# A change to a kernel

A Trainium2 kernel in raw Bass. Each change is traced through the code before it is run; then its result is given, and at the end why.

## The inputs

From the reference program:

~~~python
D_MODEL = 2048
BATCH = 1
SEQ = 256
DEPTH = 1
BRANCH_W = D_MODEL // 2
N_BRANCH = 3
RW_HEAD = 64
RW_HEADS = BRANCH_W // RW_HEAD
RW_DECAY_RANK = 64
RW_AAA_RANK = 64
RW_LN_EPS = 64e-5
RW_COLS = 4 * BRANCH_W + RW_DECAY_RANK + RW_AAA_RANK
SSD_HEAD = 64
SSD_HEADS = BRANCH_W // SSD_HEAD
SSD_GROUPS = 4
SSD_STATE = 128
SSD_CONV = 4
SSD_CHUNK = 128
SSD_XBC = BRANCH_W + 2 * SSD_GROUPS * SSD_STATE
SSD_COLS = BRANCH_W + SSD_XBC + SSD_HEADS
SSD_NORM_EPS = 1e-5
SC_CONV = 3
SC_COLS = 4 * BRANCH_W
GATE_COLS = N_BRANCH * D_MODEL
IN_COLS = RW_COLS + SSD_COLS + SC_COLS + GATE_COLS
NORM_EPS = 1e-6
kernel_name = "hybrid_rwkv7_mamba2_shortconv_gated_merge"
_drawn_inputs = setup_inputs
def setup_inputs(seed: int = 0) -> dict:
    key = jax.random.key(seed)
    ks = jax.random.split(key, 24)
    f32 = jnp.float32
    nrm = lambda k, shape, s: jax.random.normal(k, shape, f32) * s
    dt0 = jnp.exp(jax.random.uniform(ks[14], (DEPTH, SSD_HEADS), f32) * (np.log(0.1) - np.log(0.001)) + np.log(0.001))
    return {
        'x': nrm(ks[0], (BATCH, SEQ, D_MODEL), 1.0),
        'norm_w': 1.0 + nrm(ks[1], (DEPTH, D_MODEL), 0.05),
        'w_in': nrm(ks[2], (DEPTH, D_MODEL, IN_COLS), D_MODEL ** -0.5),
        'rw_mu': jax.random.uniform(ks[3], (DEPTH, RW_COLS), f32),
        'rw_w0': jax.random.uniform(ks[4], (DEPTH, BRANCH_W), f32, -6.0, 1.0),
        'rw_w2': nrm(ks[5], (DEPTH, RW_DECAY_RANK, BRANCH_W), 0.5 * RW_DECAY_RANK ** -0.5),
        'rw_a0': nrm(ks[6], (DEPTH, BRANCH_W), 0.5),
        'rw_a2': nrm(ks[7], (DEPTH, RW_AAA_RANK, BRANCH_W), 0.5 * RW_AAA_RANK ** -0.5),
        'rw_kk': 0.85 + nrm(ks[8], (DEPTH, BRANCH_W), 0.05),
        'rw_ka': 1.0 + nrm(ks[9], (DEPTH, BRANCH_W), 0.05),
        'rw_rk': nrm(ks[10], (DEPTH, RW_HEADS, RW_HEAD), 0.1),
        'rw_ln_w': 1.0 + nrm(ks[11], (DEPTH, BRANCH_W), 0.05),
        'rw_ln_b': nrm(ks[12], (DEPTH, BRANCH_W), 0.01),
        'ssd_conv_w': nrm(ks[13], (DEPTH, SSD_CONV, SSD_XBC), SSD_CONV ** -0.5),
        'ssd_conv_b': nrm(ks[15], (DEPTH, SSD_XBC), 0.01),
        'ssd_dt_bias': dt0 + jnp.log(-jnp.expm1(-dt0)),
        'ssd_a_log': jnp.log(jax.random.uniform(ks[16], (DEPTH, SSD_HEADS), f32, 1.0, 16.0)),
        'ssd_d': 1.0 + nrm(ks[17], (DEPTH, SSD_HEADS), 0.1),
        'ssd_norm_w': 1.0 + nrm(ks[18], (DEPTH, BRANCH_W), 0.05),
        'sc_conv_w': nrm(ks[19], (DEPTH, SC_CONV, BRANCH_W), SC_CONV ** -0.5),
        'w_branch': nrm(ks[20], (DEPTH, N_BRANCH, BRANCH_W, D_MODEL), BRANCH_W ** -0.5),
        'w_out': nrm(ks[21], (DEPTH, D_MODEL, D_MODEL), D_MODEL ** -0.5),
        'final_norm_w': 1.0 + nrm(ks[22], (D_MODEL,), 0.05),
    }
def setup_inputs(seed=0):
    import zlib
    import numpy as np
    out = dict(_drawn_inputs(seed))
    spreads = {}
    factors = {'rw_w2': 8.0,
     'rw_kk': 28.144,
     'rw_ka': 4.437,
     'rw_ln_w': 5.436,
     'rw_ln_b': 41.175,
     'ssd_conv_b': 8.0,
     'ssd_d': 2.846,
     'ssd_norm_w': 3.939}
    for name, (base, spread) in spreads.items():
        noise = np.random.default_rng([zlib.crc32(name.encode()), seed]).standard_normal(out[name].shape)
        drawn = base * np.exp(spread * noise) if base else spread * noise
        out[name] = __import__('jax').numpy.asarray(drawn.astype(out[name].dtype))
    for name, factor in factors.items():
        out[name] = (out[name] * factor).astype(out[name].dtype)
    return out
~~~

## The kernel

This version passes the check below. Parts that the changes do not touch are left out, as marked.

~~~python
from contextlib import ExitStack
import numpy as np
import concourse.bass as bass
from concourse import mybir
F32 = mybir.dt.float32
F32R = mybir.dt.float32r
ALU = mybir.AluOpType
ACT = mybir.ActivationFunctionType
AX = mybir.AxisListType
P = 128
D = 2048
T = 256
W = 1024
KT = D // P
CT = W // P
NG, NS = 4, 128
RW0 = 0
RANKS = 4 * W
SSD0 = RANKS + 128
DT0 = SSD0 + 2 * W + 2 * NG * NS
SC0 = DT0 + 16
GATE0 = SC0 + 4 * W
EXP_M_HALF = float(np.exp(-0.5))
RING = 4
KC = 4
CW = 256
OW = 512
OUT_BANK = (2, 0, 2, 0)
X_BANK = (4, 5, 6, 7, 0, 1)
BLK = 16
CL = 64
NC = T // CL
CPB = P // CL
MU, W0, A0, KK, KA, RK, LNW, LNB, NW, SNW = 0, 33, 41, 49, 57, 65, 73, 81, 89, 105
ROWS0 = 113
CVW, CVB, SCW = 128, 192, 208
ROWS1 = 104
PRE_STRIPS = 7
PRE = PRE_STRIPS * 4
ITER = 20
LAST = 12
MAIN_END = PRE + 7 * ITER + LAST
GATES = 12
GATE_Q = 8
GATE_END = MAIN_END + 3 * 4 * GATES
CHUNKS = GATE_END + 8 * 4
PRE_TILES = 2 * PRE_STRIPS
ITER_TILES = 10
LAST_TILES = 6
MAIN_TILES = PRE_TILES + 7 * ITER_TILES + LAST_TILES
SLOTS = 2 * ITER
AHEAD = 2
ORDER = (1, 0, 2, 3)
V_P1 = 18
V_ST = V_P1 + 6
V_XT = V_ST + 1
V_VAR = V_ST + NC
def build_program(nc, x, norm_w, w_in, rw_mu, rw_w0, rw_w2, rw_a0, rw_a2, rw_kk, rw_ka, rw_rk, rw_ln_w, rw_ln_b,
# ... lines 59 to 61 left out
    with ctx:
        def sb(name, shape, dt=F32):
            return ctx.enter_context(nc.sbuf_tensor(name, shape, dt))
        def sem(name):
            return ctx.enter_context(nc.semaphore(name))
# ... lines 67 to 80 left out
        uw = work[:, 1024:1536].rearrange("p (q n) -> p q n", q=4)
        s4 = work[:, 2048:4096].rearrange("p (q n) -> p q n", q=4)
        bc = work[:, 0:2048].rearrange("p (j t) -> p j t", j=8)
        lots = sb("lots", [P, 44, T])
        def lot(a, n=1):
            return lots[:, a, :] if n == 1 else lots[:, a:a + n, :]
        def flat(a, n):
            return lots[:, a:a + n, :].rearrange("p a t -> p (a t)")
        sh = lot(0, 4)
        gg = lot(4, 2)
        kd = lot(14)
        qq = lot(4, 4)
        bd = lot(8)
        kk, k2, kh, bv = (lot(n) for n in range(9, 13))
        nm = flat(9, 2).rearrange("p (b c e n) -> p b c e n", b=2, e=2, c=CPB)
        dts = lots[0:16, 9:15, :]
        ksq, nrm, rin, bon = (lot(n) for n in range(13, 17))
        lshift = lot(15)
        prow = lot(16).rearrange("p (a c) -> p a c", a=2)
        kr = flat(17, 2).rearrange("p (b w t) -> p b w t", b=2, w=2)
        tanhs = lot(19, 2)
        xs2, xst = lot(19), lot(20).rearrange("p (b n) -> p b n", b=2)
        sga, ls, lp = lot(21, 2), lot(23), lot(24)
        seg = flat(21, 3).rearrange("p (e n) -> p e n", e=2)
        vt = lot(25).rearrange("p (b e n) -> p b e n", b=2, e=2)
        xx = flat(26, 2)
        xx4 = xx.rearrange("p (b a n) -> p b a n", b=2, a=4)
        yz = flat(26, 2).rearrange("p (q n) -> p q n", q=4)
        tx = lot(28).rearrange("p (q w n) -> p q w n", q=4, w=2)
        p1 = lot(29)[:, 0:P].rearrange("p (q n) -> p q n", q=4)
        yc, ysq = lot(29), lot(12)
        rdiag = lot(17).rearrange("p (b t) -> p b t", b=2)
# ... lines 113 to 145 left out
        restart = sb("restart", [P, T])
        eps3 = sb("eps3", [P, 4])
        lorat = sb("lorat", [P, 2, P])
        lr = sb("lr", [P, T])
        rowst = sb("rowst", [P, 24])
        pq = sb("pq", [P, 4, 1 + T])
        adt = sb("adt", [P, 2, P])
        ad = sb("ad", [P, 4, BLK])
        t64 = sb("t64", [P, 4, 64])
        zeros = sb("zeros", [P, 512])
        t1, g1 = (zeros[:, n * P:(n + 1) * P].rearrange("p (q n) -> p q n", q=4) for n in range(2))
        tb = sb("tb", [P, 4, 2, BLK])
        st = sb("st", [P, NC, 2, 64])
        scx = sb("scx", [P, 2 + T])
        xp = sb("xp", [P, 3 + T])
        scm = sb("scm", [P, NG, 384])
        dtc = sb("dtc", [16, 4])
        acs = sb("acs", [16, T])
        acb = sb("acb", [P, 2, T])
        dat = sb("dat", [P, 2, 2, 16])
        acs_d = nc.dram_tensor("acs_rows", (CT, 2 * T), F32, kind="Internal").ap()
        ps = ctx.enter_context(nc.psum_tensor("ps", [P, 8, 512], F32))
        A, B, C, E = (ps[:, n, :] for n in range(4, 8))
        def side(n):
            return slice(64 * n, 64 * n + 64)
        def quad(n):
            return slice(32 * n, 32 * n + 32)
        def block_at(copy, i, *function):
            return copy(t64[quad(i), :, 32 * (i % 2):32 * (i % 2) + 32].rearrange("p (e b) n -> p e b n", e=2),
                        ps[quad(i), 4:6, 0:64].rearrange("p e (b n) -> p e b n", b=2), *function)
        BANKS = (0, 2, 0, 0, 2)
# ... lines 177 to 183 left out
                (CVB, ssd_conv_b.rearrange(by_tile, c=P)),
                (SCW, sc_conv_w.rearrange("a k (r c) -> (a k r) c", c=P))]
        x_in, prm_in, lora_in, dtp_in, dsk_in = (sem(n) for n in ("x_in", "prm_in", "lora_in", "dtp_in", "dsk_in"))
        first_x_in = [sem(f"first_x_in{b}") for b in range(3)]
        raw_in = [sem(f"raw_in{n}") for n in range(RING)]
        hi_done, lo_done, chunk_used = sem("hi_done"), sem("lo_done"), sem("chunk_used")
        tile_done, tile_out, y_done = sem("tile_done"), sem("tile_out"), sem("y_done")
        names = """zeros_z f_sum z_ok pad_z const_z const_b const_m const_o prm_t prm_ok prm_d x_sq x_rt x_rs x_n x_tr h_hi h_lo ranks_sh lr_ok
            bc_s bc_th bc_ok sc_mm scm_ok dt_v dt_e dt_l dt_ae acs_ok
            dt_tr dat_ok shifted lora_mm tanh_wa sig_wa cum cum_prev exps kk_ok kk_sq kk_mm kk_max kk_rt kk_rin
            kh_ok ka_t k2_ok rk_ok rk_mm bon_ok bon_b bv_ok prod_ok tr_vk tr_kb vt_ok kdbd_ok score_mm score_ok adt_ok
            ad_ok n_in sol_p sol_r sol_tr t_in tx_ok p1_mm p1_ok d_mm t1_ok t64_ok
            xv_mm xv_ok g_mm g_ok h_mm h_ok uw_mm uw_ok yz_mm yz_ok z_in nm_mm
            nm_ok state_mm state_ok y_mm yc_ok ysq_ok var_mm var_rt ln_v g_th oa_ok sc_cx sc_s sc_b sc_f oc_hi oc_ok x_s x_th xs_ok z2_ok x_tr2 xst_ok
            acs_st acb_in seg_ok seg_e seg_g yb_mm ob_d ob_ok sq_ok gn_mm gn_rt gn_r gn_ok osp_hi osp_lo gy_ok
            mg_ok mt m_hi m_lo out_mm out_ok f_sq f_act f_rs f_ok f_hi stored"""
        s = {n: sem(n) for n in names.split()}
        block = ctx.enter_context(nc.Block())
        @block.sync
        def _(sp):
            sp.dma_start(xtok[:, 0, :], x[0, 0:P, :]).then_inc(first_x_in[0], 16)
            for r0, src in rows[6:]:
                sp.dma_start(prow[r0 % P:r0 % P + src.shape[0], r0 // P, :], src).then_inc(prm_in, 16)
            for h in range(2):
                half = slice(h * 1024, h * 1024 + 1024)
                sp.dma_start(xtok[:, 1, half], x[0, P:2 * P, half]).then_inc(first_x_in[1 + h], 16)
            def slot_free(c):
                sp.wait_ge(lo_done, c - (RING - 1))
            def strip(c, cols, widths=(P, P), first=False, quarters=range(4)):
                for q in quarters:
                    if not first:
                        slot_free(c + q)
                    for at, c0, w in ((0, cols[0], widths[0]), (P, cols[1], widths[1])):
                        src = w_in[0, q * KC * P:(q + 1) * KC * P, bass.ds(c0, w)].rearrange("(k p) c -> p k c", p=P)
                        sp.dma_start(raw[:, q, :, at:at + w], src).then_inc(raw_in[q], 16)
            def block_chunk(c, slot, src):
                slot_free(c)
                for k in (1, 0):
                    sp.dma_start(raw_o[:, slot, k, :], src(k)).then_inc(raw_in[slot], 16)
            def load_lora(j):
                sp.dma_start(lorat[0:64, 0, :], rw_w2[0, :, bass.ds(j * P, P)]).then_inc(lora_in, 16)
                sp.dma_start(lorat[64:128, 1, :], rw_a2[0, :, bass.ds(j * P, P)]).then_inc(lora_in, 16)
# ... lines 226 to 235 left out
            def load_acs(j):
                sp.dma_start(acb[:].rearrange("p e t -> p (e t)"), acs_d[bass.ds(j, 1), :].broadcast_to([P, 2 * T])
                             ).then_inc(s["acb_in"], 16)
            def main(j, last):
                c = PRE + j * ITER
                strip(c, (SSD0 + W + j * P, SSD0 + j * P))
                strip(c + 4, (SC0 + j * P, SC0 + W + j * P))
                cols = (SC0 + 2 * W + j * P, SC0 + 3 * W + j * P)
                for q in range(4):
                    if q % 2 == 0:
                        strip(c + 8, cols, quarters=range(q // 2, q // 2 + 1))
                        sp.wait_ge(s["ad_ok"], j * 2 + q // 2 + 1)
                    sp.dma_start(sol_n[8 * q:8 * q + 8, :, :], ad[:, q, :]).then_inc(s["n_in"], 16)
                strip(c + 8, cols, quarters=range(2, 4))
                if not last:
                    cols = (W + (j + 1) * P, (j + 1) * P)
                    strip(c + 12, cols, quarters=range(0, 1))
                sp.wait_ge(s["sol_tr"], j + 1)
                for q in range(2):
                    sp.dma_start(tb[:, q, :, :], sol_2[8 * q:8 * q + 8, :, :, :]).then_inc(s["t_in"], 16)
                if not last:
                    strip(c + 12, cols, quarters=range(1, 4))
                    sp.wait_ge(s["lora_mm"], j + 1)
                    load_lora(j + 1)
                    sp.wait_ge(s["seg_ok"], j + 1)
                    load_acs(j + 1)
                    strip(c + 16, (2 * W + (j + 1) * P, 3 * W + (j + 1) * P))
# ... lines 263 to 270 left out
                        def src(k):
                            if y < GATE_Q:
                                return w_in[0, (2 * y + k) * P:(2 * y + k + 1) * P, bass.ds(i * OW + (GATE0 + br * D), OW)]
                            kt = 2 * (y - GATE_Q) + k
                            return w_branch[0, br, kt * P:(kt + 1) * P, bass.ds(i * OW, OW)]
# ... lines 276 to 284 left out
            def store(b, lo, hi):
                sp.dma_start(out[0, b * P:(b + 1) * P, lo:hi], z[:, b, lo:hi]).then_inc(s["stored"], 16)
# ... lines 287 to 300 left out
        def _(pool):
            gp = nc.gpsimd
            for t, v in ((ident[:], 0.0), (mask4[:], 1.0), (m16s[:], 1.0), (m16b, 1.0), (head1[:], 1.0),
# ... lines 304 to 306 left out
                gp.memset(t, v)
            gp.memset(eps3[:, 2:3], 1e-5).then_inc(s["const_z"], 1)
            pool.wait_ge(s["const_z"], 1)
            gp.affine_select(out=ident[:], in_=ident[:], compare_op=ALU.not_equal, fill=1.0, base=0,
                             pattern=[[-1, P]], channel_multiplier=1)
# ... lines 312 to 318 left out
            gp.affine_select(out=h1, in_=h1, compare_op=ALU.is_ge, fill=0.0, base=0,
                             pattern=[[-64, 2], [0, 64]], channel_multiplier=1).then_inc(s["const_z"], 1)
            pool.wait_ge(s["const_z"], 2)
            for m, n in ((mask4[:, 0, :], CPB), (mask4[:, 1, :], CPB), (m16s[:], 8), (m16b, 8)):
                v = m.rearrange("p (b u) -> p b u", b=n)
                gp.affine_select(out=v, in_=v, compare_op=ALU.is_ge, fill=0.0, base=0,
                                 pattern=[[-(P // n), n], [0, P // n]], channel_multiplier=1).then_inc(s["const_b"], 1)
            pool.wait_ge(s["const_b"], 4)
            v16 = m16b.rearrange("p (b u) -> p b u", b=8)
            gp.affine_select(out=v16, in_=v16, compare_op=ALU.is_ge, fill=0.0, base=BLK - 1,
                             pattern=[[BLK, 8], [0, BLK]], channel_multiplier=-1)
            gp.affine_select(out=h1, in_=h1, compare_op=ALU.is_ge, fill=0.0, base=63,
                             pattern=[[64, 2], [0, 64]], channel_multiplier=-1)
            gp.memset(restart[:].rearrange("p (c u) -> p c u", u=CL)[:, :, 0:1], 0.0).then_inc(s["const_m"], 1)
            def kk_unit(j):
                pool.wait_ge(s["kk_ok"], j + 1)
                pool.wait_ge(s["kk_rin"], j + 1)
                gp.tensor_tensor(kh, kk, krin, ALU.mult).then_inc(s["kh_ok"], 1)
                pool.wait_ge(s["cum"], j + 1)
                gp.tensor_tensor(lp, ls, sga[:, 0, :], ALU.subtract).then_inc(s["cum_prev"], 1)
            def main(j, last):
                pool.wait_ge(s["kh_ok"], j + 1)
                gp.tensor_tensor(bv, kh, sga[:, 1, :], ALU.mult).then_inc(s["bv_ok"], 1)
                pool.wait_ge(tile_out, j * ITER_TILES + PRE_TILES + 6)
                gp.tensor_tensor(scx[:, 2:2 + T], scb[:, 1, :], scb[:, 2, :], ALU.mult).then_inc(s["sc_cx"], 1)
                if not last:
                    kk_unit(j + 1)
            pool.wait_ge(s["sc_mm"], NG)
            gp.memset(t64[:], 0.0).then_inc(s["pad_z"], 1)
            kk_unit(0)
            with gp.Fori(0, CT - 1) as j:
                main(j, False)
            main(CT - 1, True)
            pool.wait_ge(s["ob_ok"], CT)
            pool.wait_ge(s["oa_ok"], CT)
            for j in range(CT):
                last = gp.tensor_tensor(sqs[:, j, :], o[:, 1, j, :], o[:, 1, j, :], ALU.mult)
            last.then_inc(s["sq_ok"], 1)
        @block.scalar
        def _(act):
            sc = nc.scalar
            for r0, src in rows[:6]:
                act.dma_start(prow[r0 % P:r0 % P + src.shape[0], r0 // P, :], src).then_inc(prm_in, 16)
            act.wait_ge(s["const_z"], 1)
            sc.activation(rowst[:, 6:7], eps3[:, 0:1], ACT.Sqrt)
# ... lines 364 to 366 left out
            act.wait_ge(s["x_sq"], 1)
            sc.activation(rowst[:, 2:3], rowst[:, 0:1], ACT.Sqrt, scale=1.0 / D, bias=eps3[:, 0:1]).then_inc(s["x_rt"], 1)
            for h in range(2):
                act.wait_ge(first_x_in[1 + h], 16)
# ... lines 371 to 378 left out
            def split_hi(c, slot, use, width=CW, first=False):
                act.wait_ge(raw_in[slot], use * 32)
                if not first:
                    act.wait_ge(chunk_used, c - (RING - 1))
                sc.activation(whi[:, slot, :, 0:width], raw[:, slot, :, 0:width], ACT.Copy).then_inc(hi_done, 1)
# ... lines 384 to 388 left out
            def proj(strip, t, bank, dst):
                if t == 0:
                    act.wait_ge(tile_done, strip + 1)
                else:
                    act.wait_ge(chunk_used, strip * 4 + 4)
                return sc.activation(dst, ps[:, bank, 0:T], ACT.Copy)
            def shift_tile(j, a, t, bank, strip):
                w = ORDER[2 * a + t]
                proj(strip, t, bank + t, pq[:, w, 1:1 + T])
                sc.activation(qq[:, w, :], ps[:, bank + t, 0:T], ACT.Copy,
                              scale=omm[:, bass.ds(j + w * CT, 1)]).then_inc(tile_out, 1)
            def shift_pair(j, a, bank, strip):
                for t in range(2):
                    shift_tile(j, a, t, bank, strip)
# ... lines 403 to 409 left out
            def kk_scale(j):
                act.wait_ge(s["shifted"], j * 4 + 1)
                sc.activation(ksq, sh[:, 1, :], ACT.Square, scale=prm[:, bass.ds(j + KK, 1)]).then_inc(s["kk_sq"], 1)
                sc.activation(kk, sh[:, 1, :], ACT.Copy, scale=prm[:, bass.ds(j + KK, 1)]).then_inc(s["kk_ok"], 1)
            def kk_root(j):
                act.wait_ge(s["kk_max"], j + 1)
                sc.activation(knrm, ksq, ACT.Sqrt).then_inc(s["kk_rt"], 1)
            def half_logits(j):
                act.wait_ge(s["lora_mm"], j + 1)
                sc.activation(tanhs[:, 0, :], A[:, 0:T], ACT.Tanh, scale=0.5, bias=halfb[:, bass.ds(j, 1)])
                sc.activation(tanhs[:, 1, :], C[:, 0:T], ACT.Tanh, scale=0.5,
                              bias=halfb[:, bass.ds(j + CT, 1)]).then_inc(s["tanh_wa"], 1)
                act.wait_ge(s["tanh_wa"], j + 1)
                sc.activation(sga, tanhs, ACT.Identity, scale=0.5, bias=eps3[:, 3:4]).then_inc(s["sig_wa"], 1)
# ... lines 424 to 468 left out
            def gate_split(n, i, y):
                base = MAIN_END + n * 4 * GATES
                split_hi(base + i * GATES + y, (base + y) % RING, (base + y) // RING + 1 + i * (GATES // RING))
            def sigmoids(n, i, first=False):
                for b in range(2):
                    g = 8 * n + i * 2 + b
                    if b == 0:
                        act.wait_ge(tile_done, i + (4 * n + MAIN_TILES // 2 + 1))
                    else:
                        act.wait_ge(chunk_used, i * GATES + (MAIN_END + n * 4 * GATES + GATE_Q))
                    if not first:
                        act.wait_ge(s["gy_ok"], g - 1)
                    sc.activation(sgt[:, b, :], ps[:, 2 + b, :], ACT.Sigmoid).then_inc(tile_out, 1)
            def main(j, last):
# ... lines 483 to 485 left out
                def split(c):
                    split_hi(base + c, c % RING, PRE // RING + j * (ITER // RING) + c // RING + 1)
                for t in range(2 * (LAST + GATES) if last else SLOTS):
                    if t % 2 == 0 and t // 2 < nchunks and t != 24:
                        split(t // 2 + AHEAD)
                    if t >= 2 * nchunks:
                        y = t // 2 - nchunks
                        if t % 2 == 0:
                            gate_split(0, 0, y + AHEAD)
                        elif y == GATE_Q:
                            sigmoids(0, 0, first=True)
                    if t == 0:
                        act.wait_ge(s["cum"], j + 1)
                        sc.activation(gg[:, 0, :], ls, ACT.Exp, scale=-EXP_M_HALF)
                        sc.activation(gg[:, 1, :], ls, ACT.Exp, scale=EXP_M_HALF)
                        act.wait_ge(s["cum_prev"], j + 1)
                        sc.activation(lp, lp, ACT.Exp, scale=-EXP_M_HALF).then_inc(s["exps"], 1)
                        shift_pair(j, 1, BANKS[4], strip0 - 1)
                    if t == 26:
                        act.wait_ge(s["bon_ok"], j + 1)
                        sc.activation(bon, bon, ACT.Identity, bias=prm[:, bass.ds(j + LNB, 1)]).then_inc(s["bon_b"], 1)
                        act.wait_ge(s["shifted"], j * 4 + 4)
                        sc.activation(s2g, sh[:, 3, :], ACT.Tanh, scale=0.5).then_inc(s["g_th"], 1)
                    if t == 4:
                        act.wait_ge(s["tr_kb"], j + 1)
                        sc.activation(kdbd.rearrange("p b w n -> p b (w n)"), ps[:, 6:8, 0:T], ACT.Copy
                                      ).then_inc(s["kdbd_ok"], 1)
                    if t == 6:
                        act.wait_ge(s["tr_vk"], j + 1)
                        def by_head(src):
                            return src.rearrange("p e (b n) -> p e b n", b=2)
                        sc.activation(vt.rearrange("p b e n -> p e b n"), by_head(ps[:, 6:8, T:T + P]), ACT.Copy)
                        sc.activation(xx4[:, :, 0:4:3, :].rearrange("p b e n -> p e b n"), by_head(ps[:, 6:8, T + P:2 * T]),
                                      ACT.Copy).then_inc(s["vt_ok"], 1)
                    if t == 8:
                        proj(strip0, 0, BANKS[0], xp[:, 3:3 + T]).then_inc(tile_out, 1)
                        proj(strip0, 1, BANKS[0] + 1, zp[:, 0, :])
                        sc.activation(zp[:, 1, :], ps[:, BANKS[0] + 1, 0:T], ACT.Tanh, scale=0.5).then_inc(tile_out, 1)
                    if t == 10:
                        act.wait_ge(s["acb_in"], j * 16 + 16)
# ... lines 526 to 531 left out
                        act.wait_ge(s["seg_ok"], j + 1)
                        sc.activation(seg, seg, ACT.Exp, scale=-1.0).then_inc(s["seg_e"], 1)
                    if t == V_XT + 1:
                        act.wait_ge(s["x_tr2"], j + 1)
# ... lines 536 to 606 left out
            def split_merged(i):
                act.wait_ge(s["mt"], i + 1)
                src = ps[:, 4 + 2 * (i % 2):6 + 2 * (i % 2), :].rearrange("p a (k t) -> p (a k) t", k=2)
                sc.activation(hhi[:, 4 * i:4 * i + 4, :], src, ACT.Copy).then_inc(s["m_hi"], 1)
# ... lines 611 to 638 left out
            def outs(i, tail):
                for y in range(AHEAD + 1, 8 if tail else 8 + AHEAD + 1):
                    if i == 0 and y == 5:
                        split_merged(3)
                    split_hi(GATE_END + i * 8 + y, y % RING, GATE_END // RING + 1 + i * 2 + y // RING)
                for b in range(1 if tail else 2):
                    act.wait_ge(s["out_ok"], i * 2 + (b + 1))
                    sc.activation(sqd[:, b, :], xtok[:, b, bass.ds(i * OW, OW)], ACT.Square,
                                  accum_out=rowst[:, bass.ds(i + (8 + 4 * b), 1)]).then_inc(s["f_sq"], 1)
# ... lines 648 to 651 left out
            def row_root(b):
                act.wait_ge(s["f_sum"], b + 1)
                sc.activation(rowst[:, 2 + b:3 + b], rowst[:, b:b + 1], ACT.Sqrt, scale=1.0 / D, bias=eps3[:, 0:1]
                              ).then_inc(s["f_act"], 1)
                act.wait_ge(s["f_rs"], b + 1)
            row_root(0)
            act.wait_ge(s["z_ok"], 7)
            sc.activation(z[:, 0, 1024:D], z[:, 0, 1024:D], ACT.Copy, scale=rowst[:, 4:5]).then_inc(s["f_hi"], 1)
            act.wait_ge(s["out_ok"], 8)
            sc.activation(sqd[:, 1, :], xtok[:, 1, 3 * OW:4 * OW], ACT.Square, accum_out=rowst[:, 15:16]).then_inc(s["f_sq"], 1)
            row_root(1)
            act.wait_ge(s["z_ok"], 8)
            for q in (2, 3):
                part = z[:, 1, q * OW:(q + 1) * OW]
                sc.activation(part, part, ACT.Copy, scale=rowst[:, 5:6]).then_inc(s["f_hi"], 1)
            act.wait_ge(s["f_hi"], 3)
            act.dma_start(out[0, P:2 * P, 3 * OW:D], z[:, 1, 3 * OW:D]).then_inc(s["stored"], 16)
        @block.vector
        def _(dve):
            v = nc.vector
            tt, ts, stt = v.tensor_tensor, v.tensor_scalar, v.scalar_tensor_tensor
            v.memset(zeros[:], 0.0).then_inc(s["zeros_z"], 1)
            def token_scale(b):
                dve.wait_ge(s["x_rt"], b + 1)
                v.reciprocal(rowst[:, 4 + b:5 + b], rowst[:, 2 + b:3 + b]).then_inc(s["x_rs"], 1)
                dve.wait_ge(s["x_rs"], b + 1)
                ts(rdiag[:, b, :], ident[:], rowst[:, 4 + b:5 + b], None, ALU.mult).then_inc(s["x_n"], 1)
            dve.wait_ge(s["const_z"], 2)
            token_scale(0)
            dve.wait_ge(s["const_m"], 1)
            for e in range(2):
                i = slice(64 - 64 * e, 128 - 64 * e)
                v.tensor_copy(st[i, :, e, :], ident[i, i].unsqueeze(1).broadcast_to([64, NC, 64]))
            v.tensor_copy(mask4[:, 3, :], mask4[:, 1, :])
            tt(mask4[:, 2, :], mask4[:, 0, :], m16s[:], ALU.subtract)
            stt(centre[:], head1[:], -1.0 / 64, ident[:], ALU.mult, ALU.add)
            v.tensor_reduce(id32[:], ident[:].rearrange("p (a n) -> p n a", a=4), AX.X, ALU.add)
            v.tensor_reduce(par[:].rearrange("p h u -> p (h u)"), m16b.rearrange("p (a n) -> p n a", a=4), AX.X, ALU.add
                            ).then_inc(s["const_o"], 1)
            token_scale(1)
            def split_lo(c, slot, width=CW):
                dve.wait_ge(hi_done, c + 1)
                tt(wlo[:, slot, :, 0:width], raw[:, slot, :, 0:width], whi[:, slot, :, 0:width].bitcast(F32),
                   ALU.subtract).then_inc(lo_done, 1)
            def conv_tap(done, at, ch, k):
                tap = prm[:, bass.ds(ch + (CVW + 16 * k), 1)]
                if k:
                    dve.wait_ge(done, at + k)
                    op = stt(cv, xp[:, k:k + T], tap, cv, ALU.mult, ALU.add)
                else:
                    op = ts(cv, xp[:, 0:T], tap, prm[:, bass.ds(ch + CVB, 1)], ALU.mult, ALU.add)
                op.then_inc(done, 1)
            def conv4(done, at, ch):
                for k in range(4):
                    conv_tap(done, at, ch, k)
            split_lo(0, 0, P + 16)
            dve.wait_ge(s["prm_ok"], 1)
            for k in range(KT):
                dve.wait_ge(s["h_hi"], k + 1)
                stt(hlo[:, k, :], ps[:, X_BANK[k % 6], 0:T], prm[:, NW + k:NW + k + 1], hhi[:, k, :].bitcast(F32),
                    ALU.mult, ALU.subtract).then_inc(s["h_lo"], 1)
                if k in (3, 7, 11):
                    split_lo(1 + k // 4, 1 + k // 4, P + 16)
            ts(omm[:], prm[:, MU:MU + 33], -1.0, 1.0, ALU.mult, ALU.add)
            ts(halfb[:], prm[:, W0:W0 + 16], 0.5, None, ALU.mult).then_inc(s["prm_d"], 1)
            def shift(j, w):
                dve.wait_ge(tile_out, PRE_TILES + j * ITER_TILES - 3 + ORDER[w])
                stt(sh[:, w, :], pq[:, w, 0:T], prm[:, bass.ds(j + (MU + w * CT), 1)], qq[:, w, :], ALU.mult, ALU.add
                    ).then_inc(s["shifted"], 1)
            def kk_floor(j):
                dve.wait_ge(s["kk_mm"], j + 1)
                ts(ksq, B[:, 0:T], 1e-24, None, ALU.max).then_inc(s["kk_max"], 1)
            def kk_recip(j):
                dve.wait_ge(s["kk_rt"], j + 1)
                v.reciprocal(krin, knrm).then_inc(s["kk_rin"], 1)
            def decays(j):
                dve.wait_ge(s["sig_wa"], j + 1)
                v.tensor_tensor_scan(ls, restart[:], sga[:, 0, :], 0.0, ALU.mult, ALU.add).then_inc(s["cum"], 1)
# ... lines 730 to 781 left out
            def gate_split(n, i, y):
                base = MAIN_END + n * 4 * GATES
                split_lo(base + i * GATES + y, (base + y) % RING)
# ... lines 785 to 799 left out
            def main(j, last):
# ... lines 801 to 803 left out
                def col(at):
                    return prm[:, bass.ds(j + at, 1)]
                def scores(b):
                    def high(e):
                        q = 2 * b + e
                        tt(s4[:, q, :], ps[:, 4 + e, :], mask4[:].rearrange("p a t -> p (a t)"), ALU.mult
                           ).then_inc(s["score_ok"], 1)
# ... lines 811 to 823 left out
                def solve_step(k):
                    r = 7 - k
                    prod = sol_m[:, 0:2 * k * k].rearrange("p (h t i) -> p h t i", h=2, i=k)
                    n = sol_n8[:, :, 17 * r + 1:17 * r + 1 + k]
                    x = sol_t8[:, :, 33 * (r + 1):33 * (r + 1) + 32 * k].rearrange("p h (i t) -> p h t i", t=32)[:, :, 0:k, :]
                    if k > 1:
                        dve.wait_ge(s["sol_r"], j * 9 + k - 1)
                    tt(prod, n.unsqueeze(2).broadcast_to([32, 2, k, k]), x, ALU.mult).then_inc(s["sol_p"], 1)
                    dve.wait_ge(s["sol_p"], j * 9 + k)
                    v.tensor_reduce(sol_t8[:, :, 33 * r + 1:33 * r + 1 + k], prod, AX.X, ALU.add).then_inc(s["sol_r"], 1)
                def solve_corner(k):
                    a, b = slice(0, 8), slice(8, 16)
                    prod = sol_m[:, 0:512].rearrange("p (r t i) -> p r t i", r=8, i=8)
                    left, right, dst = ((sol_n[:, a, b], sol_t[:, b, b], sol_w[:]) if k == 8 else
                                        (sol_t[:, a, a], sol_w[:], sol_t[:, a, b]))
                    dve.wait_ge(s["sol_r"], j * 9 + k - 1)
                    tt(prod, left.unsqueeze(2).broadcast_to([32, 8, 8, 8]),
                       right.rearrange("p i t -> p t i").unsqueeze(1).broadcast_to([32, 8, 8, 8]), ALU.mult
                       ).then_inc(s["sol_p"], 1)
                    dve.wait_ge(s["sol_p"], j * 9 + k)
                    v.tensor_reduce(dst, prod, AX.X, ALU.add).then_inc(s["sol_r"], 1)
                def seg_times(e, b):
                    r = slice(0, T) if b == 0 else slice(T, 384)
                    return stt(seg[:, e, r].unsqueeze(1), seg[:, e, r].unsqueeze(1),
                               dat[:, 1, b, bass.ds(2 * j + e, 1)],
                               scm[:, bass.ds(j // 2, 1), r], ALU.mult, ALU.mult)
                for t in range(2 * (LAST + GATES) if last else SLOTS):
# ... lines 851 to 853 left out
                        gate_split(0, 0, t // 2 - nchunks + AHEAD)
                    if t == 0:
                        dve.wait_ge(s["kh_ok"], j + 1)
                        ts(k2, sga[:, 1, :], -1.0, col(KA), ALU.add, ALU.mult).then_inc(s["ka_t"], 1)
                        dve.wait_ge(s["ka_t"], j + 1)
                        stt(k2, k2, 1.0, sh[:, 1, :], ALU.add, ALU.mult).then_inc(s["k2_ok"], 1)
                    if t == 1:
                        dve.wait_ge(s["exps"], j + 1)
                        dve.wait_ge(s["k2_ok"], j + 1)
                        tt(kr[:, :, 1, :], sh[:, 0, :].rearrange("p (b t) -> p b t", b=2),
                           gg[:, 0, :].rearrange("p (b t) -> p b t", b=2), ALU.mult)
                        tt(kd, k2, gg[:, 1, :], ALU.mult)
                        dve.wait_ge(s["kh_ok"], j + 1)
                        tt(kr[:, :, 0, :], kh.rearrange("p (b t) -> p b t", b=2),
                           lp.rearrange("p (b t) -> p b t", b=2), ALU.mult)
                        dve.wait_ge(s["bv_ok"], j + 1)
                        stt(bd, bv, -1.0, gg[:, 1, :], ALU.mult, ALU.mult).then_inc(s["prod_ok"], 1)
                    if t == 1:
                        shift(j, 2)
                    if t == 20:
                        shift(j, 3)
                    if t == 4:
                        scores(0)
                    if t == 6:
                        scores(1)
                    if t == 17:
# ... lines 880 to 886 left out
                    if t == V_P1 + 1:
# ... lines 888 to 890 left out
                        dve.wait_ge(s["rk_mm"], j + 1)
                        tt(bon, E[:, T:2 * T], sh[:, 2, :], ALU.mult).then_inc(s["bon_ok"], 1)
                    if t == V_P1 + 1:
                        dve.wait_ge(s["d_mm"], j + 1)
# ... lines 895 to 898 left out
                    if t == V_P1 + 5:
                        for b in range(2):
                            dve.wait_ge(s["nm_mm"], j * 2 + b + 1)
                            if b == 1:
                                dve.wait_ge(s["yz_ok"], j + 1)
                            tt(nm[:, b].rearrange("p c e n -> p c (e n)"), ps[:, 4:6, T:T + P] if b else ps[:, 6:8, 0:P],
                               ident[:].unsqueeze(1).broadcast_to([P, CPB, P]), ALU.add).then_inc(s["nm_ok"], 1)
                            if b == 0:
                                for e in range(2):
                                    h = slice(64 * e, 64 * e + 64)
                                    op = ts(st[h, 1, e, :], C[h, T:T + 64], gg[h, 0, CL - 1:CL], None, ALU.mult)
                                op.then_inc(s["state_ok"], 1)
                        for e in range(2):
                            h = slice(64 * e, 64 * e + 64)
                            op = tt(yz[h, e:4:2, :], yz[h, e:4:2, :], kr[h, :, 1, :], ALU.add)
                        op.then_inc(s["z_in"], 1)
                    if t == 27:
                        dve.wait_ge(s["shifted"], j * 4 + 4)
                        dve.wait_ge(s["g_th"], j + 1)
                        stt(s2g, s2g, 1.0, sh[:, 3, :], ALU.add, ALU.mult)
                    if V_ST + 1 <= t < V_ST + NC - 1:
                        c = t - V_ST
                        dve.wait_ge(s["state_mm"], j * (NC - 2) + c)
                        for e in range(2):
                            h = slice(64 * e, 64 * e + 64)
                            op = ts(st[h, c + 1, e, :], A[h, h], gg[h, 0, CL * c + CL - 1:CL * c + CL], None, ALU.mult)
                        op.then_inc(s["state_ok"], 1)
                        y = V_ST + 2 * (c - 1)
                        if y // 2 < nchunks:
                            split_lo(base + y // 2 + AHEAD, (y // 2 + AHEAD) % RING)
                        else:
                            gate_split(0, 0, y // 2 - nchunks + AHEAD)
                    if t == 8:
                        stt(bon, sh[:, 0, :], col(RK), k2, ALU.mult, ALU.mult).then_inc(s["rk_ok"], 1)
                    if t == 9:
                        dve.wait_ge(s["n_in"], j * 64 + 64)
# ... lines 935 to 944 left out
                    if t == 21:
                        dve.wait_ge(s["dat_ok"], 1)
                        dve.wait_ge(s["seg_e"], j + 1)
                        seg_times(0, 0)
# ... lines 949 to 951 left out
                    if t == 22:
                        dve.wait_ge(s["x_th"], j + 1)
                        stt(xs2, cvt, 1.0, cv, ALU.add, ALU.mult).then_inc(s["xs_ok"], 1)
                    if t == 20:
                        dve.wait_ge(tile_out, nt + 2)
                        stt(zp[:, 1, :], zp[:, 1, :], 1.0, zp[:, 0, :], ALU.add, ALU.mult).then_inc(s["z2_ok"], 1)
                    if t == V_XT + 1:
                        dve.wait_ge(s["xs_ok"], j + 1)
# ... lines 960 to 1008 left out
            def split_merged(i):
                r = slice(4 * i, 4 * i + 4)
                dve.wait_ge(s["m_hi"], i + 1)
                src = ps[:, 4 + 2 * (i % 2):6 + 2 * (i % 2), :].rearrange("p a (k t) -> p (a k) t", k=2)
                tt(hlo[:, r, :], src, hhi[:, r, :].bitcast(F32), ALU.subtract).then_inc(s["m_lo"], 1)
# ... lines 1014 to 1044 left out
            def outs(i, tail):
# ... lines 1046 to 1050 left out
                def residual(b):
                    if b == 0:
                        dve.wait_ge(s["out_mm"], i + 1)
                    else:
                        dve.wait_ge(chunk_used, i * 8 + (GATE_END + 8))
                    tt(xtok[:, b, cols], ps[:, OUT_BANK[i] + b, :], xtok[:, b, cols], ALU.add).then_inc(s["out_ok"], 1)
                def weighted(b):
                    dve.wait_ge(s["out_ok"], i * 2 + (b + 1))
                    tt(z[:, b, cols], xtok[:, b, cols], fnw[:, cols], ALU.mult).then_inc(s["z_ok"], 1)
                def row_scale(b):
                    dve.wait_ge(s["f_sq"], 7 + b)
                    v.tensor_reduce(rowst[:, b:b + 1], rowst[:, 8 + 4 * b:12 + 4 * b], AX.X, ALU.add).then_inc(s["f_sum"], 1)
                    dve.wait_ge(s["f_act"], b + 1)
                    v.reciprocal(rowst[:, 4 + b:5 + b], rowst[:, 2 + b:3 + b]).then_inc(s["f_rs"], 1)
                    dve.wait_ge(s["f_rs"], b + 1)
                def scaled(b, q):
                    part = z[:, b, q * OW:(q + 1) * OW]
                    ts(part, part, rowst[:, 4 + b:5 + b], None, ALU.mult).then_inc(s["f_ok"], 1)
                if not tail:
                    residual(0)
# ... lines 1071 to 1084 left out
                scaled(1, 0)
                scaled(1, 1)
            for i in range(4):
                outs(i, i == 3)
        @block.tensor
        def _(pe):
            mm, tr = nc.tensor.matmul, nc.tensor.transpose
            pe.wait_ge(s["zeros_z"], 1)
            for n in range(4):
                mm(ps[:, 4 + n % 2, :], zeros[:, 0:P], zeros[:], start=True, stop=True)
            pe.wait_ge(s["const_z"], 2)
            def x_tile(k, b):
                return mm(ps[:, X_BANK[k % 6], b * P:(b + 1) * P], xtok[:, b, k * P:(k + 1) * P], rdiag[:, b, :],
                          start=True, stop=True)
            pe.wait_ge(s["x_n"], 1)
            for k in range(6):
                x_tile(k, 0)
            pe.wait_ge(prm_in, 13 * 16)
            tr(ps[:, 3, 0:ROWS0], prow[0:ROWS0, 0, :], ident[0:ROWS0, 0:ROWS0])
# ... lines 1104 to 1107 left out
            pe.wait_ge(s["prm_ok"], 1)
            def triple(dst, wcol, slot, k, khi, klo, first, last, ready=lambda: None):
                a, b = whi[:, slot, k, wcol], wlo[:, slot, k, wcol]
                mm(dst, a, khi, start=first, stop=False)
                mm(dst, a, klo, start=False, stop=False)
                ready()
                return mm(dst, b, khi, start=False, stop=last)
            def half_chunk(c, slot, q, t, bank, ready=lambda: None):
                if t == 0:
                    pe.wait_ge(lo_done, c + 1)
                for k in range(KC):
                    kt = q * KC + k
                    op = triple(ps[:, bank + t, 0:T], slice(t * P, t * P + P), slot, k, hhi[:, kt, :],
                                hlo[:, kt, :], kt == 0, kt == 4 * KC - 1, ready if k == KC - 1 else lambda: None)
                if q == 3 and t == 0:
                    op.then_inc(tile_done, 1)
                if t == 1:
                    op.then_inc(chunk_used, 1)
            def norm_and_logits(j):
                pe.wait_ge(s["kk_sq"], j + 1)
                mm(B[:, 0:T], head1[:], ksq, start=True, stop=True).then_inc(s["kk_mm"], 1)
                pe.wait_ge(lora_in, j * 32 + 32)
                mm(A[:, 0:T], lorat[0:64, 0, :], lr[0:64, :], start=True, stop=True)
                mm(C[:, 0:T], lorat[64:128, 1, :], lr[64:128, :], start=True, stop=True).then_inc(s["lora_mm"], 1)
# ... lines 1132 to 1199 left out
            def merged_by_channel(i):
                pe.wait_ge(s["mg_ok"], 8 + 2 * i + 2)
                if i >= 2:
                    pe.wait_ge(s["m_lo"], i - 1)
                for k in range(4):
                    for b in range(2):
                        op = tr(ps[:, 4 + 2 * (i % 2) + k // 2, (k % 2) * T + b * P:(k % 2) * T + b * P + P],
                                merged[:, b, (4 * i + k) * P:(4 * i + k + 1) * P], ident[:])
                op.then_inc(s["mt"], 1)
# ... lines 1209 to 1212 left out
                def score(b):
                    for m, src in ((0, kd), (1, bd)):
                        for e in range(2):
                            r = slice(64 * e, 64 * e + 64)
                            for c in range(CPB):
                                u = slice(CL * c, CL * c + CL)
                                dst = ps[u, 4 + e, :].rearrange("p (m w t) -> p m w t", m=2, w=2)[:, m, :, u]
                                op = mm(dst, src[r, b * P + CL * c:b * P + CL * c + CL], kr[r, b, :, u], start=True, stop=True)
                            if m == 1:
                                op.then_inc(s["score_mm"], 1)
# ... lines 1223 to 1241 left out
                def outputs(q):
                    for c in range(CPB):
                        for f in range(2):
                            mm(ps[side(f), 4 + c, q * 64:q * 64 + 64], uw[side(c), 2 * (q % 2) + q // 2, side(f)],
                               s4[side(c), q, 3 * P + 64 * c:3 * P + 64 * c + 64], start=q == 0, stop=False, skip_group_check=True)
                def transition(b, bank, col):
                    for e in range(2):
                        for c in range(CPB):
                            for f in range(2):
                                mm(ps[side(f), bank + c, col + e * 64:col + e * 64 + 64], uw[side(c), 2 * e + b, side(f)],
                                   kdbd[side(c), b, 1, side(e)], start=b == 0 and e == 0, stop=False, skip_group_check=True)
                    for e in range(2):
                        for c in range(CPB):
                            op = mm(ps[side(1 - e), bank + c, col + e * 64:col + e * 64 + 64], vt[side(c), b, e, :],
                                    kdbd[side(c), b, 0, side(e)], start=False, stop=True, skip_group_check=True)
                    return op
# ... lines 1258 to 1444 left out
NAMES = ["x", "norm_w", "w_in", "rw_mu", "rw_w0", "rw_w2", "rw_a0", "rw_a2", "rw_kk", "rw_ka", "rw_rk", "rw_ln_w",
         "rw_ln_b", "ssd_conv_w", "ssd_conv_b", "ssd_dt_bias", "ssd_a_log", "ssd_d", "ssd_norm_w", "sc_conv_w",
         "w_branch", "w_out", "final_norm_w"]
def kernel(**inputs):
# ... lines 1449 to 1452 left out
    for name in NAMES:
        a = np.ascontiguousarray(inputs[name])
        arrays[f"in_{name}"] = a
        args.append(nc.dram_tensor(f"in_{name}", a.shape, mybir.dt.from_np(a.dtype), kind="ExternalInput").ap())
    args.append(nc.dram_tensor("out_y", (1, T, D), F32, kind="ExternalOutput").ap())
# ... lines 1458 to 1461 left out
~~~

## The check

Each version is built for the chip and then run in the instruction-level simulator with its race detector on. The run must end, and the outputs must be finite and agree with the reference within bounds. A version can fail by a data race, a semaphore race, a deadlock, NaN or inf, wrong values, a read of memory that it has not written, or a refusal by the build. The simulator fills memory that was never written with NaN and refuses most reads of bytes that still belong to an earlier tile. The race detector takes semaphore waits and drains, with what follows from them, as order. Queue order serves between TensorE's matmuls and transposes, except in the row-tile case below; on another engine it does not order a compute instruction's write after an earlier compute instruction's read, whatever the distance. It also counts as data races, when nothing orders them, two engines on one PSUM bank and 32-partition quadrant, reads included; two matmuls from different row tiles of one tiling mode into one bank and quadrant; and two Pool instructions in which different Q7 cores both read or both write the same 16 partitions, the cores being counted from each operand's start partition. A wait on an engine's compute instruction covers its earlier compute instructions. Most reads of SBUF or PSUM bytes last written under another tensor's name are refused, padding included.

## Change 1, to the kernel above

~~~diff
--- before.py
+++ after.py
@@ -87,7 +87,7 @@
         def flat(a, n):
             return lots[:, a:a + n, :].rearrange("p a t -> p (a t)")
         sh = lot(0, 4)
-        gg = lot(4, 2)
+        gg = lot(5)
         kd = lot(14)
         qq = lot(4, 4)
         bd = lot(8)
@@ -100,7 +100,7 @@
         kr = flat(17, 2).rearrange("p (b w t) -> p b w t", b=2, w=2)
         tanhs = lot(19, 2)
         xs2, xst = lot(19), lot(20).rearrange("p (b n) -> p b n", b=2)
-        sga, ls, lp = lot(21, 2), lot(23), lot(24)
+        sga, ls = lot(21, 2), lot(23)
         seg = flat(21, 3).rearrange("p (e n) -> p e n", e=2)
         vt = lot(25).rearrange("p (b e n) -> p b e n", b=2, e=2)
         xx = flat(26, 2)
@@ -152,8 +152,10 @@
         adt = sb("adt", [P, 2, P])
         ad = sb("ad", [P, 4, BLK])
         t64 = sb("t64", [P, 4, 64])
-        zeros = sb("zeros", [P, 512])
+        zeros = sb("zeros", [P, 256 + NC * (CL + 1)])
         t1, g1 = (zeros[:, n * P:(n + 1) * P].rearrange("p (q n) -> p q n", q=4) for n in range(2))
+        steps = zeros[:, 256:].rearrange("p (c t) -> p c t", c=NC)
+        upto, ahead = (steps[:, :, n:n + CL].rearrange("p (b c) t -> p b c t", b=2) for n in (1, 0))
         tb = sb("tb", [P, 4, 2, BLK])
         st = sb("st", [P, NC, 2, 64])
         scx = sb("scx", [P, 2 + T])
@@ -190,7 +192,7 @@
         tile_done, tile_out, y_done = sem("tile_done"), sem("tile_out"), sem("y_done")
         names = """zeros_z f_sum z_ok pad_z const_z const_b const_m const_o prm_t prm_ok prm_d x_sq x_rt x_rs x_n x_tr h_hi h_lo ranks_sh lr_ok
             bc_s bc_th bc_ok sc_mm scm_ok dt_v dt_e dt_l dt_ae acs_ok
-            dt_tr dat_ok shifted lora_mm tanh_wa sig_wa cum cum_prev exps kk_ok kk_sq kk_mm kk_max kk_rt kk_rin
+            dt_tr dat_ok shifted lora_mm tanh_wa sig_wa cum fill_mm z_one exps kk_ok kk_sq kk_mm kk_max kk_rt kk_rin
             kh_ok ka_t k2_ok rk_ok rk_mm bon_ok bon_b bv_ok prod_ok tr_vk tr_kb vt_ok kdbd_ok score_mm score_ok adt_ok
             ad_ok n_in sol_p sol_r sol_tr t_in tx_ok p1_mm p1_ok d_mm t1_ok t64_ok
             xv_mm xv_ok g_mm g_ok h_mm h_ok uw_mm uw_ok yz_mm yz_ok z_in nm_mm
@@ -334,10 +336,9 @@
                 pool.wait_ge(s["kk_ok"], j + 1)
                 pool.wait_ge(s["kk_rin"], j + 1)
                 gp.tensor_tensor(kh, kk, krin, ALU.mult).then_inc(s["kh_ok"], 1)
-                pool.wait_ge(s["cum"], j + 1)
-                gp.tensor_tensor(lp, ls, sga[:, 0, :], ALU.subtract).then_inc(s["cum_prev"], 1)
             def main(j, last):
                 pool.wait_ge(s["kh_ok"], j + 1)
+                pool.wait_ge(s["sig_wa"], j + 1)
                 gp.tensor_tensor(bv, kh, sga[:, 1, :], ALU.mult).then_inc(s["bv_ok"], 1)
                 pool.wait_ge(tile_out, j * ITER_TILES + PRE_TILES + 6)
                 gp.tensor_tensor(scx[:, 2:2 + T], scb[:, 1, :], scb[:, 2, :], ALU.mult).then_inc(s["sc_cx"], 1)
@@ -496,10 +497,9 @@
                             sigmoids(0, 0, first=True)
                     if t == 0:
                         act.wait_ge(s["cum"], j + 1)
-                        sc.activation(gg[:, 0, :], ls, ACT.Exp, scale=-EXP_M_HALF)
-                        sc.activation(gg[:, 1, :], ls, ACT.Exp, scale=EXP_M_HALF)
-                        act.wait_ge(s["cum_prev"], j + 1)
-                        sc.activation(lp, lp, ACT.Exp, scale=-EXP_M_HALF).then_inc(s["exps"], 1)
+                        act.wait_ge(s["z_one"], 1)
+                        sc.activation(steps[:, :, 1:], ls.rearrange("p (c t) -> p c t", c=NC), ACT.Exp, scale=-EXP_M_HALF)
+                        sc.activation(gg, ls, ACT.Exp, scale=EXP_M_HALF).then_inc(s["exps"], 1)
                         shift_pair(j, 1, BANKS[4], strip0 - 1)
                     if t == 26:
                         act.wait_ge(s["bon_ok"], j + 1)
@@ -689,6 +689,8 @@
             v.tensor_reduce(par[:].rearrange("p h u -> p (h u)"), m16b.rearrange("p (a n) -> p n a", a=4), AX.X, ALU.add
                             ).then_inc(s["const_o"], 1)
             token_scale(1)
+            dve.wait_ge(s["fill_mm"], 1)
+            v.memset(steps[:, :, 0:1], 1.0).then_inc(s["z_one"], 1)
             def split_lo(c, slot, width=CW):
                 dve.wait_ge(hi_done, c + 1)
                 tt(wlo[:, slot, :, 0:width], raw[:, slot, :, 0:width], whi[:, slot, :, 0:width].bitcast(F32),
@@ -860,14 +862,14 @@
                     if t == 1:
                         dve.wait_ge(s["exps"], j + 1)
                         dve.wait_ge(s["k2_ok"], j + 1)
-                        tt(kr[:, :, 1, :], sh[:, 0, :].rearrange("p (b t) -> p b t", b=2),
-                           gg[:, 0, :].rearrange("p (b t) -> p b t", b=2), ALU.mult)
-                        tt(kd, k2, gg[:, 1, :], ALU.mult)
+                        def by_chunk(src):
+                            return src.rearrange("p (b c t) -> p b c t", b=2, c=CPB)
+                        tt(kr[:, :, 1, :].rearrange("p b (c t) -> p b c t", c=CPB), by_chunk(sh[:, 0, :]), upto, ALU.mult)
+                        tt(kd, k2, gg, ALU.mult)
                         dve.wait_ge(s["kh_ok"], j + 1)
-                        tt(kr[:, :, 0, :], kh.rearrange("p (b t) -> p b t", b=2),
-                           lp.rearrange("p (b t) -> p b t", b=2), ALU.mult)
+                        tt(kr[:, :, 0, :].rearrange("p b (c t) -> p b c t", c=CPB), by_chunk(kh), ahead, ALU.mult)
                         dve.wait_ge(s["bv_ok"], j + 1)
-                        stt(bd, bv, -1.0, gg[:, 1, :], ALU.mult, ALU.mult).then_inc(s["prod_ok"], 1)
+                        stt(bd, bv, -1.0, gg, ALU.mult, ALU.mult).then_inc(s["prod_ok"], 1)
                     if t == 1:
                         shift(j, 2)
                     if t == 20:
@@ -906,7 +908,7 @@
                             if b == 0:
                                 for e in range(2):
                                     h = slice(64 * e, 64 * e + 64)
-                                    op = ts(st[h, 1, e, :], C[h, T:T + 64], gg[h, 0, CL - 1:CL], None, ALU.mult)
+                                    op = ts(st[h, 1, e, :], C[h, T:T + 64], steps[h, 0, CL:CL + 1], None, ALU.mult)
                                 op.then_inc(s["state_ok"], 1)
                         for e in range(2):
                             h = slice(64 * e, 64 * e + 64)
@@ -921,7 +923,7 @@
                         dve.wait_ge(s["state_mm"], j * (NC - 2) + c)
                         for e in range(2):
                             h = slice(64 * e, 64 * e + 64)
-                            op = ts(st[h, c + 1, e, :], A[h, h], gg[h, 0, CL * c + CL - 1:CL * c + CL], None, ALU.mult)
+                            op = ts(st[h, c + 1, e, :], A[h, h], steps[h, c, CL:CL + 1], None, ALU.mult)
                         op.then_inc(s["state_ok"], 1)
                         y = V_ST + 2 * (c - 1)
                         if y // 2 < nchunks:
@@ -1091,7 +1093,8 @@
             mm, tr = nc.tensor.matmul, nc.tensor.transpose
             pe.wait_ge(s["zeros_z"], 1)
             for n in range(4):
-                mm(ps[:, 4 + n % 2, :], zeros[:, 0:P], zeros[:], start=True, stop=True)
+                op = mm(ps[:, 4 + n % 2, :], zeros[:, 0:P], zeros[:, 0:512], start=True, stop=True)
+            op.then_inc(s["fill_mm"], 1)
             pe.wait_ge(s["const_z"], 2)
             def x_tile(k, b):
                 return mm(ps[:, X_BANK[k % 6], b * P:(b + 1) * P], xtok[:, b, k * P:(k + 1) * P], rdiag[:, b, :],
~~~

### Trace

1. Hunks in order.
   - `gg` shrinks from lots 4 and 5 to lot 5.
   - `lp` (lot 24) is dropped.
   - `zeros` grows from 512 to 256 + 4*65 = 516 words. `steps` views words 256..515 as [P,4,65]. `upto` and `ahead` view columns 1..64 and 0..63 of each chunk.
   - Semaphore `cum_prev` is replaced by `fill_mm` and `z_one`.
   - Pool loses its wait on `cum` and the `lp` subtraction, and waits for `sig_wa` before `bv`.
   - Scalar's exponentials go to `steps[:, :, 1:]` and `gg`, and the third one is gone.
   - Vector gains a memset of column 0.
   - The products read `upto`, `gg` and `ahead`.
   - Both state scalings read `steps[h, c, CL:CL + 1]`.
   - The warm-up matmuls read `zeros[:, 0:512]` and the last one increments `fill_mm`.

2. Do the values agree? `restart` is zero at every 64th column, so the scan gives ls[0] = sga[0] and ls[t] = ls[t-1] + sga[t] within a chunk. The old `lp` was ls - sga, which is ls[t-1], or 0 at a chunk start. Its exponential is then 1. In `steps`, column 0 is 1 and column n+1 is exp(-k*ls[n]). `ahead` at t=0 reads column 0, which is 1; at t=1 it reads ls[0]; at t=63 it reads ls[62]. `upto` reads ls[0]..ls[63]. The two differ from the old values only by rounding.

3. Chunk indices: `"p (b c) t -> p b c t", b=2` maps chunk 2b+c, and `by_chunk` splits 256 tokens as b, c, t with c=2 and t=64. Token 128b+64c+t meets chunk 2b+c. The destination `kr[:, :, 1, :]` has b stride 256, c stride 64 and t stride 1. For the state, the old `gg[h, 0, CL - 1:CL]` is ls[63], now column 64 of chunk 0. The loop runs t=25 and 26, so c=1 and 2. Old indices 127 and 191 become column 64 of chunks 1 and 2, as required.

4. Operand legality: the new products have three free dimensions, the same rank as the printed `[32, 2, k, k]` multiply, and all lie in SBUF from partition 0. The Exp output is [P,4,64] against `ls` rearranged to the same shape. The pointer scalar `steps[h, ...]` starts on the same partition as `st[h]`. The largest word is 256+3*65+64 = 515, inside 516. Growth is 16 bytes per partition before padding.

5. Start-up: can the memset of column 0 (words 256, 321, 386, 451) hit a matmul still reading `zeros[:, 0:512]`? Vector runs `dve.wait_ge(s["fill_mm"], 1)`, and that increment sits on the fourth matmul, which covers the first three. Words 512..515 are zeroed by `v.memset(zeros[:], 0.0)` and not read by PE. The fourth matmul needs only `zeros_z`, which Vector raised at its start, so there is no cycle. Scalar waits for `z_one` before writing columns 1..64, so its first write also follows the matmuls and the whole-tile memset.

6. Who writes column 0 afterwards? Scalar writes only `1:`. `t1` and `g1` occupy words 0..255. The ones therefore persist through j=0..7. Any other reader of words 256..511 as zeros would be in unprinted lines; none is printed.

7. Reuse across j: Scalar overwrites `steps` at t=0 of j+1, while Vector last reads it at t=26 of j. In the old code lot 4 was both `gg[:, 0, :]`, with that same last read, and `qq[:, 0, :]`, which `shift_tile` rewrites on Scalar before that t=0. The wait that guarded the earlier `qq` write precedes the new Exp on Scalar and orders it as well. The line holding it is unprinted, but no hunk removes it. The kr reads at t=1 are followed by `prod_ok`, earlier still.

8. Lot 5: `gg` overwrites `qq[:, 1, :]`, read by the shift of w=1. `kk_scale` on Scalar has waited `shifted >= j*4 + 1`, the w=1 shift, before this Exp through `kk_sq` and the norm chain. Lot 4 no longer holds `gg`, so an old overlap vanishes.

9. Pool's lost `cum` wait: `bv` reads `sga[:, 1, :]`, and Scalar writes all of `sga` before `sig_wa`. The wait for j+1 sits right before the multiply. At j=0 it needs 1, in the last trip 8; each j increments once, from one engine. `kk_unit` no longer reads `ls`.

10. Does `bv` now start too early over `ysq`, also lot 12? Removing `cum` drops cover from the scan in `decays` and from what Vector had waited for right before it. What remains is `kk_rin`, behind `kk_max` and `kk_mm`, plus `sig_wa`, behind `lora_mm`. Both come from `norm_and_logits(j+1)` on PE. The PE position of the variance matmul is unprinted, but V_VAR is 28 and the next w=1 strip, chunks c+12..c+15, runs through slots 24..31, before its kk norm. PE completes matmuls in program order, as the Trainium skill's TensorE page states, so the `ysq` read lies behind the awaited matmul. At j=0 the `dts` overlay also includes lot 11, which `kh` already wrote without `cum`.

11. Scalar's lost `cum_prev` wait: it also covered Pool's scx multiply of j-1, which reads `scb`. Scalar rewrites `scb` later than t=8. By t=4 it waits for `tr_kb`, which follows `prod_ok`, which follows `kh_ok` j+1; Pool issues that kh after the previous scx. The `sga` and `seg` overlay is guarded the same way: `bv_ok` precedes `prod_ok`, so Pool's sga read ends before Scalar's step t=10.

12. Pool's scx write formerly also followed `cum`. It still waits for `tile_out` +6, and Scalar reaches that count only after its own t=0 `cum` wait. The next `ls` scan follows Vector's `exps` wait.

13. Names: `lp` and `cum_prev` have no printed use left. A left-out use of `gg[:, 0]` or of `by_chunk` before its definition cannot be excluded, and nothing printed shows one.

14. Weighing: no certain fault appears. The riskiest new access is Scalar's Exp into `steps` inside the former zero tile. It is closed at start by `act.wait_ge(s["z_one"], 1)` behind `fill_mm`, and across trips by the ordering that already protected lot 4. Remaining doubt lies in unprinted readers of `zeros` and in the place of the variance work. The forecast is a pass.

Verdict before the run: it passes the check (chance of passing: 84 in 100).

### Result

The version passed the check. It also gave the right result on a Trainium2 chip.

## Why change 1 passed

A near version failed with a data race:

~~~text
RaceCondition: Single-core race (core 0)
READ(lots) without proper synchronization with prior op WRITE(lots) which is Activation instruction #98, but this READ is only synchronized with Activation instructions through #95.
Prior Instruction I-1420 : ACT Activation wait:S[tanh_wa]>=1 out=[dt.float32@lots_set+5376:[[11264, 128], [1, 512]]] in=[dt.float32@lots_set+4864:[[11264, 128], [1, 512]], dt.float32@eps3_set+3:[[4, 128], [1, 1]], 0.5, 0] func=ActivationFunctionType.Identity  update:S[sig_wa]++1
[cut]
~~~

From that version to this one:

~~~diff
--- before.py
+++ after.py
@@ -339,4 +339,5 @@
             def main(j, last):
                 pool.wait_ge(s["kh_ok"], j + 1)
+                pool.wait_ge(s["sig_wa"], j + 1)
                 gp.tensor_tensor(bv, kh, sga[:, 1, :], ALU.mult).then_inc(s["bv_ok"], 1)
                 pool.wait_ge(tile_out, j * ITER_TILES + PRE_TILES + 6)
~~~

The change removes `pool.wait_ge(s["cum"], j + 1)` together with the `lp` subtraction. That wait did a second job. `decays` waits for `sig_wa` before the scan that raises `cum`, so Pool's `cum` wait in `kk_unit` also ordered the later multiply, `gp.tensor_tensor(bv, kh, sga[:, 1, :], ALU.mult)`, after Scalar's write of `sga`. The waits left in `kk_unit` reach Scalar through `kk_ok` and `kk_rin`; `kk_rin` leads back only to `kk_rt`, not to the sigmoid work.

`pool.wait_ge(s["sig_wa"], j + 1)` restores the edge directly, and the near version differs only by lacking it. Its message names Activation #98: Identity, waiting for `tanh_wa` at 1, updating `sig_wa`, output at offset 5376 = 21*256, two lots wide, which is `sga` in the first trip. The read was synchronized only through #95. The message shown does not name the reader; it is likely Pool's `bv` multiply. #95 is likely the `knrm` root, with the two Tanh activations between it and #98.

The deciding rule comes from the check and the message: a read on another engine needs a wait, direct or inherited, that covers the writer.

The trace in hindsight. The forecast was right. Step 9 decided it: it names the lost `cum` wait, the read of `sga[:, 1, :]` and the `sig_wa` wait, with the right counts of 1 in the first trip and 8 in the last. It did not trace that `kk_rin` alone falls short; the near version's run adds that. Step 7 rested on an unprinted wait guarding the earlier `qq` write, step 10 on the unprinted place of the variance matmul, step 11 on unprinted `scb` writes and transposes, and step 13 on the absence of unprinted uses. The simulator pass settles those doubts for the check's race detector and build; the separate chip run gave the right result.

To carry over. When a removed instruction takes a semaphore wait with it, list the later reads on that engine that inherited order from the wait, and check that each one's writer is still covered, as for `sga` behind `cum`.
